# A change to a kernel

A Trainium2 kernel in Tile. Each change is traced through the code before it is run; then its result is given, and at the end why.

## The inputs

From the reference program:

~~~python
D_MODEL = 1024
BATCH = 1
SEQ = 256
DEPTH = 2
N_MIXERS = 2
BLOCK_Q = 128
DA_HEADS = 8
DA_HEAD_DIM = 64
SB_HEADS = 16
SB_HEAD_DIM = 64
REL_BUCKETS = 32
REL_MAX_DIST = 128
MOE_GROUPS = 4
MOE_EXPERTS_PER_GROUP = 8
MOE_TOP_K = 2
MOE_HIDDEN = 512
N_EXPERTS = MOE_GROUPS * MOE_EXPERTS_PER_GROUP
DEEPNORM_ALPHA = (2 * DEPTH) ** 0.25
DEEPNORM_BETA = (8 * DEPTH) ** -0.25
LN_EPS = 1e-5
RMS_EPS = 1e-6
NEG_INF = -1e30
N_DA_LAYERS = (DEPTH + 1) // 2
N_SB_LAYERS = DEPTH // 2
CTX_LEN = 256
GRID_W = 64
EPS = 1e-6
N_MOD = 6
HEAD_DIM = 64
ATTN_WIDTH = D_MODEL // 2
N_HEADS = ATTN_WIDTH // HEAD_DIM
N_KV_HEADS = 2
Q_PER_KV = N_HEADS // N_KV_HEADS
ROPE_THETA = 10000.0
ATTN_BLOCK = 128
SSD_WIDTH = D_MODEL - ATTN_WIDTH
SSD_HEAD_DIM = 64
SSD_HEADS = SSD_WIDTH // SSD_HEAD_DIM
SSD_GROUPS = 2
HEADS_PER_GROUP = SSD_HEADS // SSD_GROUPS
D_STATE = 128
CONV_WIDTH = 5
SSD_CHUNK = 128
D_FF = -(-8 * D_MODEL // (3 * 256)) * 256
Q_DIM = N_HEADS * HEAD_DIM
def setup_inputs(seed=0):
    out = dict(first_inputs(seed))
    for name, value in second_inputs(seed + 1).items():
        if name != "x":
            out[name + "_2"] = value
    return out
def setup_inputs(seed=0):
    import zlib
    import numpy as np
    out = dict(_drawn_inputs(seed))
    spreads = {}
    factors = {'da_lq1': 4.206,
     'da_lk2': 6.759,
     'da_subln_g': 4.682,
     'moe_b_group': 5.202,
     'moe_b_expert': 7.425,
     'norm_mix_post_2': 2.763,
     'norm_ffn_post_2': 2.818,
     'q_norm_2': 8.0,
     'k_norm_2': 8.0,
     'conv_b_2': 4.811,
     'd_skip_2': 3.513,
     'ssd_norm_2': 2.776}
    for name, (base, spread) in spreads.items():
        noise = np.random.default_rng([zlib.crc32(name.encode()), seed]).standard_normal(out[name].shape)
        drawn = base * np.exp(spread * noise) if base else spread * noise
        out[name] = jnp.asarray(drawn.astype(out[name].dtype))
    for name, factor in factors.items():
        out[name] = (out[name] * factor).astype(out[name].dtype)
    return out
~~~

## The kernel

This version passes the check below. Parts that the changes do not touch are left out, as marked.

~~~python
import math
from contextlib import ExitStack, nullcontext
import concourse.bass as bass
from concourse import mybir
F32 = mybir.dt.float32
F32R = mybir.dt.float32r
BF = mybir.dt.bfloat16
I32 = mybir.dt.int32
U32 = mybir.dt.uint32
AF = mybir.ActivationFunctionType
OP = mybir.AluOpType
AX = mybir.AxisListType
# ... lines 13 to 31 left out
class Env:
# ... lines 33 to 36 left out
        tag, bufs = self.psum[name]
# ... lines 38 to 43 left out
    def tmp(self):
        return self.wk.tile([128, 512], F32, name="tmp", tag="tmp", bufs=self.ntmp)
    def hold(self, name):
        return self.wk.tile([128, 512], F32, name=name, tag=name, bufs=self.held[name]) if name in self.held else self.tmp()
class Net:
    def __init__(self, tc, ins, out):
        self.tc, self.nc, self.I, self.out = tc, tc.nc, ins, out
# ... lines 51 to 57 stand in the diff
        kw = {"reuse_waits": "tile"}
        if side is not None:
            kw["side"] = side
        if space is not None:
            kw["space"] = space
        return (stack or self.stack).enter_context(self.tc.tile_pool(name=name, bufs=bufs, **kw))
    def setup(self):
        nc, cp = self.nc, self.consts
        io = cp.tile([128, 128], F32, name="iota_f")
        nc.gpsimd.iota(io, pattern=[[1, 128]], base=0, channel_multiplier=0, allow_small_or_imprecise_dtypes=True)
        pc = cp.tile([128, 1], F32, name="iota_p")
        nc.gpsimd.iota(pc, pattern=[[0, 1]], base=0, channel_multiplier=1, allow_small_or_imprecise_dtypes=True)
        self.iota_f, self.iota_p = io, pc
        self.ident = cp.tile([128, 128], F32, name="ident")
        nc.vector.tensor_scalar(self.ident, io, pc, None, op0=OP.is_equal)
        self.identr = cp.tile([128, 128], F32R, name="identr")
        nc.vector.tensor_copy(self.identr, self.ident)
        self.after = cp.tile([128, 128], BF, name="after")
        nc.vector.tensor_scalar(self.after, io, pc, None, op0=OP.is_gt)
        self.ones_b = cp.tile([128, 128], BF, name="ones_b")
        nc.vector.memset(self.ones_b, 1.0)
        self.ones = cp.tile([128, 128], F32, name="ones")
        nc.vector.memset(self.ones, 1.0)
# ... lines 81 to 89 stand in the diff
        self.nc.gpsimd.dma_start(t, bass.AP(tensor=src.tensor, offset=src.offset, ap=[[0, 128], [1, n]]))
        return t
    def rsqrt_cols(self, out, var, mul, eps, n):
        nc = self.nc
        ins = nc.vector.tensor_scalar(out, var, mul, eps, op0=OP.mult, op1=OP.add).ins
        return ins, nc.gpsimd.tensor_tensor(out=out, in0=out, in1=self.mhalf[:, :n], op=OP.pow).ins
# ... lines 96 to 100 left out
    def split_w(self, pool, w, bufs=3, pairs=False, second=None):
# ... lines 102 to 106 left out
        for k0 in range(0, nk, step):
# ... lines 108 to 117 left out
            else:
                with ExitStack() as es:
                    for ins in behind[k0 // step] if behind else ():
                        es.enter_context(self.tc.issue_after(ins))
                    self.copied = nc.scalar.copy(hi, wk).ins
                    E = second if second is not None and k0 else nc.vector
# ... lines 124 to 128 left out
    def mm3(self, out, lhs, rhs, first, last):
        PE = self.nc.tensor
        (ah, al), (bh, bl) = lhs, rhs
        PE.matmul(out, ah, bh, start=first, stop=False, skip_group_check=True)
        PE.matmul(out, ah, bl, start=False, stop=False, skip_group_check=True)
        return PE.matmul(out, al, bh, start=False, stop=last, skip_group_check=True).ins
    def ln_begin(self, pool, width, name=""):
        n = Env()
        n.st = pool.tile([128, 2, 1024 // width, 6], F32, name="st" + name)
        n.mv = pool.tile([128, 2, 2], F32, name="mv" + name)
        n.rs = pool.tile([128, 2], F32, name="rs" + name)
        n.nm = pool.tile([128, 2], F32, name="nm" + name)
        return n
    def ln_finish(self, n):
        V = self.nc.vector
        for tt in range(2):
            V.bn_aggr(out=n.mv[:, tt], in_=n.st[:, tt])
        n.powed = self.rsqrt_cols(n.rs, n.mv[:, :, 1], 1.0, LN_EPS, 2)[1]
        n.scaled = V.scalar_tensor_tensor(n.nm, n.mv[:, :, 0], -1.0, n.rs, op0=OP.mult, op1=OP.mult).ins
    def ln_row(self, n, x, tt, E):
        if E is self.nc.scalar:
            return E.activation(x[:, tt], x[:, tt], AF.Identity, bias=n.nm[:, tt:tt + 1], scale=n.rs[:, tt:tt + 1])
# ... lines 151 to 166 left out
    def attend(self, l, x, res, cx, lp, norm):
        nc, I = self.nc, self.I
        V, A, PE = nc.vector, nc.scalar, nc.tensor
        nm = "da" if l == 0 else "sb"
        with ExitStack() as es:
            ap = self.pool(f"att{l}", stack=es)
            wk = self.pool(f"attw{l}", 2, stack=es)
            ps = self.pool(f"attp{l}", 1, PSUM, stack=es)
# ... lines 175 to 182 left out
            if norm is None:
# ... lines 184 to 190 left out
            else:
# ... lines 192 to 198 left out
                with self.tc.high_priority():
                    ins = [self.ln_row(norm, x, tt, V).ins for tt in range(2)][1]
                    self.behind = [[[ins], [norm.powed]]]
                    early = self.split_w(wk, self.weights(I[nm + "_wq"][0].rearrange("(p k) n -> p k n", k=8), 8, 0, 256), second=nc.gpsimd)
# ... lines 203 to 214 left out
            def proj_T(w, dst, scale, early=None):
                view = w.rearrange("(p k) n -> p k n", k=8)
                for c in range(4):
                    ws = self.split_w(wk, self.weights(view, 8, c * 256, 256)) if c or early is None else early
# ... lines 219 to 224 left out
                    units("q" if dst is qT else "k", c)
                return last
            def proj_tok(loads, act, done, mid=lambda c: None, early=None):
                for c in range(4):
                    ws = self.split_w(wk, loads(c)) if c or early is None else early
# ... lines 230 to 238 left out
            proj_T(I[nm + "_wq"][0], qT, 1.0 if nm == "da" else 0.125, early)
            last = proj_T(I[nm + "_wk"][0], kT, 1.0)
            if nm == "sb":
                self.table = self.log_exp()
            with self.tc.issue_after(last), self.tc.issue_after(self.halved) if norm is not None else nullcontext():
                wr, sb = self.router(l, lp, wk, ps)
            if cx is not None:
                nc.sync.dma_start(cx, I["ctx_2"][0].rearrange("(t p) d -> p t d", p=128))
                self.transpose_in(ps, cx, 1)
            pre = res.tile([128, 2, 1024], F32, name="pre", tag="xb")
            self.ctx_rms(wk, ps)
            vv = I[nm + "_wv"][0].rearrange("(p k) n -> p k n", k=8)
            proj_tok(lambda c: self.weights(vv, 8, c * 256, 256), (xh, xl),
                     lambda c, p: A.copy(v[:, :, c * 256:(c + 1) * 256], p))
            ov = I[nm + "_wo"][0].rearrange("(k p) n -> p k n", p=128)
            oh = ap.tile([128, 8, 256], F32R, name="oh", tag="hi")
            ol = ap.tile([128, 8, 256], F32R, name="ol", tag="lo")
            stages = (self.diff_heads if nm == "da" else self.stick_heads)(l, ap, wk, ps, qT, kT, v, oh, ol, last)
# ... lines 257 to 269 left out
            def turn(c):
# ... lines 271 to 281 left out
            def done(c, p):
# ... lines 283 to 285 left out
                for tt in range(2):
                    V.bn_stats(out=n.st[:, tt, c], in_=pre[:, tt, cols])
                if c:
                    logits(c - 1)
            proj_tok(lambda c: self.weights(ov, 8, c * 256, 256), (oh, ol), done, lambda c: turn(c - 1) if c else None,
# ... lines 291 to 293 left out
            with self.tc.high_priority():
                turn(3)
# ... lines 296 to 303 left out
    def ctx_rms(self, wk, ps):
        nc, X = self.nc, self.X[1]
        G, PE = nc.gpsimd, nc.tensor
        sums = None
        for k in range(0, 8, 2):
            sq = wk.tile([128, 512], F32, name="sq2", tag="xt")
            x = X[:, k:k + 2].rearrange("p k t -> p (k t)")
            G.tensor_tensor(out=sq, in0=x, in1=x, op=OP.mult)
            if sums is not None:
# ... lines 313 to 320 left out
    def router(self, l, lp, wk, ps):
        nc, I = self.nc, self.I
# ... lines 323 to 333 left out
        for k0 in (0, 4):
# ... lines 335 to 341 left out
            parts.append(t)
# ... lines 343 to 347 left out
    def rel_bias(self, ap, wk, ps):
        nc, I = self.nc, self.I
# ... lines 350 to 361 left out
        bf = self.X[0]
# ... lines 363 to 374 left out
    def diff_heads(self, l, ap, wk, ps, qT, kT, v, oh, ol, behind):
        nc, I = self.nc, self.I
# ... lines 377 to 389 left out
        o = self.X[0].rearrange("p h (t e) -> p t h e", t=2)
        ssq = ap.tile([128, 8, 2], F32, name="ssq")
        def weigh(h, _):
# ... lines 393 to 406 left out
            for c, s in enumerate(ss):
                for qt, cols in blocks:
                    V.tensor_reduce(out=m[:, qt, c:c + 1], in_=s[:, cols], axis=AX.X, op=OP.max, negate=True)
# ... lines 410 to 415 left out
            at = wk.tile([128, 384], F32, name="at", tag="at")
# ... lines 417 to 420 left out
        def turn(h, at):
# ... lines 422 to 446 left out
        return weigh, turn, values, norm
    def stick_heads(self, l, ap, wk, ps, qT, kT, v, oh, ol, behind):
# ... lines 449 to 458 left out
        def fails(j, _):
            out = []
            for c in range(2):
# ... lines 462 to 473 left out
                out.append((s, e))
# ... lines 475 to 497 left out
    def setup2(self):
        nc, cp, I = self.nc, self.consts, self.I
        V = nc.vector
        self.tri = cp.tile([128, 2, 128], F32, name="tri")
        V.tensor_scalar(self.tri[:, 0], self.iota_f, self.iota_p, None, op0=OP.is_ge)
        V.tensor_scalar(self.tri[:, 1], self.iota_f, self.iota_p, None, op0=OP.is_le)
        self.mask = cp.tile([128, 2, 128], BF, name="mask")
        V.tensor_scalar(self.mask, self.tri, 1.0, -NEG, op0=OP.subtract, op1=OP.mult)
        self.identb = cp.tile([128, 128], BF, name="identb")
        V.tensor_copy(self.identb, self.ident)
        self.bo = cp.tile([128, 2], F32, name="bo")
        V.tensor_scalar(self.bo[:, 1:2], self.iota_p, 63.5, None, op0=OP.is_gt)
        V.tensor_scalar(self.bo[:, 0:1], self.iota_p, 63.5, None, op0=OP.is_lt)
        self.cols = cp.tile([128, 2, 180], F32, name="cols2")
        nc.gpsimd.dma_start(self.cols, I["c_cols"].rearrange("l p c -> p l c"))
# ... lines 513 to 520 stand in the diff
            p = ps.tile([128, 2, 256], F32, name="xtp", tag="pj", bufs=2)
            for k in range(2):
                for tt in range(2):
                    nc.tensor.transpose(p[:, k, tt * 128:(tt + 1) * 128], src[:, tt, (k0 + k) * 128:(k0 + k + 1) * 128], self.ident)
            (nc.scalar.copy if k0 % 4 else nc.vector.tensor_copy)(self.X[s][:, k0:k0 + 2], p)
    def mod_units(self, l, c0, c1, part_tile, bank, apart=False):
        nc, I = self.nc, self.I
        V, A, PE = nc.vector, nc.scalar, nc.tensor
        if l + c0 == 0:
            cp = self.consts
            self.sc = cp.tile([128, 8, 32], F32, name="silu_c")
# ... lines 532 to 534 left out
            self.sel = cp.tile([128, 8], F32, name="sel")
            V.tensor_reduce(out=self.sel, in_=self.ident.rearrange("p (g r) -> p r g", g=4)[:, 0:8, :], axis=AX.X, op=OP.add)
        view = I["w_mod_2"][l].rearrange("(k p) n -> p k n", p=128)
        pending = None
        def turn(part, c):
# ... lines 540 to 544 left out
        for c in range(c0, c1):
# ... lines 546 to 552 left out
            if pending is not None:
                turn(*pending)
# ... lines 555 to 561 left out
            if pending is not None and (apart or c == c1 - 1):
                turn(*pending)
                pending = None
            yield
    def env(self, name, stack, psum, ntmp, nsplit, held={}):
        e = Env()
        e.stack, e.name, e.psum = stack, name, psum
        e.hp = self.pool(name + "h", stack=stack)
        e.wk = self.pool(name + "w", 1, stack=stack)
        e.ps = self.pool(name + "p", 1, PSUM, stack=stack)
        e.ntmp, e.nsplit, e.held = ntmp, nsplit, held
        e.other = iter(())
        e.rc = e.first = e.ss = None
        e.behind = e.turned = None
        e.after = (0, 0, 0)
# ... lines 577 to 591 left out
    def block(self, e, b, second=None):
        if e.first is None:
            return self.split_block(e, b, second)
        (made, ws), e.first = e.first, None
        assert made == b
        return ws
    def make_ahead(self, e):
        if e.blocks:
            b = e.blocks.pop(0)
            e.first = b, self.split_block(e, b, e.second if b[0] == "w_in_2" else None)
    def mixer_blocks(self, l, states_only):
        cols = [1792, 1280, 1536] + ([512] if states_only else [2048, 768, 1024, 512, 0, 256])
        return [("w_in_2", l, 0, 8, c) for c in cols] + ([] if states_only else [("w_out_2", l, 0, 8, c) for c in range(0, 1024, 256)])
# ... lines 605 to 639 left out
    def sum_rows(self, ss, sq, first, last):
        for k in range(2):
            for t in range(2):
                ins = self.nc.tensor.matmul(ss[:, t:t + 1], sq[:, k, t * 128:(t + 1) * 128], self.ones[:, 0:1],
                                            start=first and k + t == 0, stop=last and k == 1, skip_group_check=True).ins
# ... lines 645 to 656 left out
    def norm_in(self, e, l, s, gain, scale, shift):
        nc = self.nc
        V, A = nc.vector, nc.scalar
        X, mod = self.X[s], self.mods[l]
# ... lines 661 to 666 left out
        begin = rc is None and ss is None
        after, e.after = e.after, (0, 0, 0)
        with self.tc.high_priority():
            if begin:
                ss = e.bank("ss", [128, 4])
                sq = [e.tmp().rearrange("p (k t) -> p k t", k=2) for _ in range(4)]
                for i in range(4):
                    squared = A.activation(sq[i], X[:, 2 * i:2 * i + 2], AF.Square).ins
# ... lines 675 to 677 left out
                with self.tc.issue_after(e.turned) if e.turned is not None else nullcontext():
# ... lines 679 to 681 left out
            if rc is None:
# ... lines 683 to 686 left out
        if e.behind is not None:
# ... lines 688 to 691 left out
        for k in range(0, 8, 2):
            t = e.tmp().rearrange("p (k t) -> p k t", k=2)
            for j in range(2):
                sh = mod[:, shift + k + j, s:s + 1]
                V.scalar_tensor_tensor(t[:, j], X[:, k + j], a[:, k + j:k + j + 1], rb, op0=OP.mult, op1=OP.mult)
# ... lines 697 to 703 left out
    def post_norm(self, e, s, m, ss, fills=None):
        V = self.nc.vector
        X = self.X[s]
# ... lines 707 to 710 left out
        if e.ahead:
            b = e.ahead.pop(0)
            e.first = b, self.split_block(e, b, e.second if b[0] == "w_in_2" else None)
        with self.tc.high_priority():
            rb, ins = self.on_rows(e, self.rstd(e, ss, D))
            ts = [e.tmp().rearrange("p (k t) -> p k t", k=2) for _ in range(4)]
            scaled = lambda i: V.tensor_tensor(out=ts[i], in0=m[:, 2 * i:2 * i + 2], in1=rb[:, None, :].to_broadcast([128, 2, 256]),
                                               op=OP.mult)
            added = lambda i, E: E.tensor_tensor(out=X[:, 2 * i:2 * i + 2], in0=X[:, 2 * i:2 * i + 2], in1=ts[i], op=OP.add)
# ... lines 720 to 726 left out
            if fills:
                e.ss = e.bank("ss", [128, 4])
                for i in (0, 2, 1, 3):
                    squared = self.nc.scalar.activation(ts[i], X[:, 2 * i:2 * i + 2], AF.Square).ins
# ... lines 731 to 740 left out
    def ffn(self, l, s, e, spans, m):
        nc, I = self.nc, self.I
        V, A = nc.vector, nc.scalar
        fh = self.norm_in(e, l, s, 64, 32, 24)
        pa = None
        most = max(b - a for a, b in spans)
        with ExitStack() as es:
            fp = self.pool(e.name + f"f{l}", stack=es)
            if m is None:
                m = fp.tile([128, 8, 256], F32, name="m2")
            for f0, f1 in spans:
                first, final = f0 == 0, f1 == 22
                ah = fp.tile([128, most, 256], F32R, name="ah", tag="ah")
                al = fp.tile([128, most, 256], F32R, name="al", tag="al")
                for c in range(f0 // 2, f1 // 2):
                    p = self.gemm2(e, ("w_gate_2", l, 0, 8, c * 256), fh, late=s + c == 0)
                    t = e.tmp().rearrange("p (k t) -> p k t", k=2)
                    A.activation(t, p, AF.Silu)
                    if pa is None:
                        pa = self.out_gain(e, l, s, 72, 40)
                    yield
                    p = self.gemm2(e, ("w_up_2", l, 0, 8, c * 256), fh)
                    V.tensor_tensor(out=t, in0=t, in1=p, op=OP.mult)
                    fi = slice(2 * c - f0, 2 * c - f0 + 2)
                    A.copy(ah[:, fi], t)
                    V.tensor_tensor(out=al[:, fi], in0=t, in1=f(ah[:, fi]), op=OP.subtract)
                    yield
                ss = None
                for c in range(4):
                    p = e.bank("acc", [128, 2, 256])
                    for k0 in range(f0, f1, 8):
                        nk = min(8, f1 - k0)
                        ws = self.block(e, ("w_down_2", l, k0, nk, c * 256))
                        for k in range(nk):
                            i = k0 + k - f0
                            for j in range(2):
                                cs = slice(j * 128, (j + 1) * 128)
                                self.mm3(p[:, j], (ws[k][0][:, cs], ws[k][1][:, cs]), (ah[:, i], al[:, i]), i + j == 0, i == f1 - f0 - 1)
# ... lines 779 to 783 left out
                    if not first:
# ... lines 785 to 788 left out
                    if final:
                        if ss is None:
                            ss = e.bank("ss", [128, 4])
                        ins = self.add_squares(e.tmp(), ss, src, 2 * c, c == 3)
# ... lines 793 to 796 left out
    def mixer(self, l, s, e, m, states_only=False):
        nc, I = self.nc, self.I
        V, A, PE, G = nc.vector, nc.scalar, nc.tensor, nc.gpsimd
        col, kept, lag = self.cols[:, l], self.kept[l], s == 0
        live = []
        def advance(g):
            return next(g, live) is not live
        def tick():
            live[:] = [g for g in live if advance(g)]
        def spawn(g):
            if lag:
                if advance(g):
                    live.append(g)
# ... lines 810 to 814 left out
        mp = self.pool(e.name + f"m{l}", stack=ms)
        wdt = mp.tile([128, 8, 32], F32, name="wdt")
        G.memset(wdt, 0.0)
        nc.scalar.dma_start(wdt[:, :, 0:8], wv[:, :, 2304:2312])
        rows = mp.tile([128, 552], F32, name="rows2")
        rsrc = I["c_rows"][l]
        nc.gpsimd.dma_start(rows, bass.AP(tensor=rsrc.tensor, offset=rsrc.offset, ap=[[0, 128], [1, 552]]))
        if s == 0:
            rot = mp.tile([128, 128], F32, name="rot")
            nc.gpsimd.dma_start(rot, I["c_rot"])
            rope = e.tmp().rearrange("p (s t) -> p s t", s=2)
            nc.gpsimd.dma_start(rope, I["c_rope"].rearrange("s p t -> p s t"))
        h = self.norm_in(e, l, s, 48, 8, 0)
        if s == 0:
            cw = mp.tile([128, 2, 2, 256], F32, name="cw")
# ... lines 830 to 835 left out
        dt = mp.tile([128, 2, 2, 8], F32, name="dt")
        dab = mp.tile([128, 2, 2, 8], F32, name="dab")
        na = mp.tile([128, 16], F32, name="nega")
        da = mp.tile([128, 2, 2, 8], F32, name="da")
        nac = mp.tile([128, 2, 2, 8], F32, name="nac")
        eac = mp.tile([128, 2, 2, 8], F32, name="eac")
        cdec = mp.tile([128, 2, 2, 8], F32, name="cdec")
        dte = mp.tile([128, 2, 2, 8], F32, name="dte")
        exps = []
        def steps():
# ... lines 846 to 852 left out
            part = e.tmp()[:, :256]
# ... lines 854 to 869 left out
            cum = e.bank("sm", [128, 2, 2, 2, 8])
            for d in range(2):
                PE.matmul(cum[:, 0, d], tri[:, d], da[:, d], start=True, stop=True, skip_group_check=True)
            PE.matmul(cum[:, 1], self.ones, da, start=True, stop=True, skip_group_check=True)
            V.tensor_scalar(nac, cum[:, 0], -1.0, None, op0=OP.mult)
            A.activation(eac, cum[:, 0], AF.Exp)
            A.activation(cdec, cum[:, 1], AF.Exp)
# ... lines 877 to 885 stand in the diff
                raw = e.tmp().rearrange("p (k t) -> p k t", k=2)
                A.copy(raw, p)
            for j in range(2):
                ci = c0 + j
                t = e.tmp()[:, :256]
                if lag:
# ... lines 892 to 901 left out
            if dst is None:
# ... lines 903 to 909 left out
        def heads(raw, out, i, J):
            n = J * 256
            sq = e.tmp()[:, :n].rearrange("p (j t) -> p j t", j=J)
# ... lines 913 to 920 left out
            rx = e.tmp()[:, :n].rearrange("p (t c d) -> p t c d", c=2, d=64)
# ... lines 922 to 935 left out
            t2 = e.tmp()[:, :n].rearrange("p (j t) -> p j t", j=J)
# ... lines 937 to 942 left out
        yield from spawn(conv(4, p, BT, Bt))
        yield
        for c in range(2):
            xc = e.tmp().rearrange("p (k t) -> p k t", k=2)
            p = self.gemm2(e, w_in(1280 + 256 * c), h, second=e.second)
            tick()
            yield from spawn(conv(2 * c, p, xc, xs[:, :, c * 256:(c + 1) * 256].rearrange("p t (j d) -> p t j d", j=2)))
            yield
        if not states_only:
# ... lines 952 to 957 left out
        if not states_only:
# ... lines 959 to 964 left out
        def scan():
            if not states_only:
                GT = mp.tile([128, 2, 2, 128], F32, name="GT")
# ... lines 968 to 973 left out
                y = self.X[0][:, 0:4].rearrange("p (t k) c -> p t (k c)", t=2) if s else mp.tile([128, 2, 512], F32, name="y")
                for t in range(2):
                    V.tensor_tensor(out=heads8(y[:, t]), in0=heads8(xs[:, t]),
                                    in1=rows[:, 32:40][:, :, None].to_broadcast([128, 8, 64]), op=OP.mult)
                yield
            sts = [None if s else kept["st"][d] for d in range(2)]
            def weigh(d, t, g):
# ... lines 981 to 986 left out
                dec = e.tmp().rearrange("p (h i) -> p h i", h=4)
# ... lines 988 to 992 left out
            def carried(d, t):
# ... lines 994 to 997 left out
                ye = e.tmp()
                V.tensor_tensor(out=heads8(ye), in0=heads8(yi), in1=eac[:, d, t][:, :, None].to_broadcast([128, 8, 64]), op=OP.mult)
                V.tensor_tensor(out=y[:, t], in0=y[:, t], in1=ye, op=OP.add)
            def own(box, d, t, g, dec, xdt):
                if g == 0:
                    box.append(e.bank("y", [128, 512]))
# ... lines 1004 to 1010 left out
            def state(d, t, xdt):
                xde = e.tmp()
                V.tensor_tensor(out=heads8(xde), in0=heads8(xdt), in1=dte[:, d, t][:, :, None].to_broadcast([128, 8, 64]), op=OP.mult)
                sp = e.bank("yi", [128, 512])
                for g in range(2):
                    PE.matmul(sp[:, g * 256:(g + 1) * 256], Bt[:, t, g], xde[:, g * 256:(g + 1) * 256], start=True, stop=True,
                              skip_group_check=True)
                st = sts[d]
                ns = kept["st"][d] if s else e.wk.tile([128, 512], F32, name="st", tag="st", bufs=2)
                if st is None:
                    V.tensor_copy(ns, sp)
                else:
                    V.tensor_tensor(out=heads8(ns), in0=heads8(st), in1=cdec[:, d, t][:, :, None].to_broadcast([128, 8, 64]), op=OP.mult)
# ... lines 1024 to 1026 left out
            for i in range(2):
                for d in range(2):
                    t = i if d == 0 else 1 - i
                    xdt = e.hold("xdt")
                    V.tensor_tensor(out=heads8(xdt), in0=heads8(xs[:, t]), in1=dt[:, t, d][:, :, None].to_broadcast([128, 8, 64]),
                                    op=OP.mult)
                    keep = i == 0 or s == 1
                    if states_only:
# ... lines 1035 to 1038 left out
                    for g in range(2):
                        dec = weigh(d, t, g)
                        if late is not None:
                            late()
                        if g == 0 and sts[d] is not None:
# ... lines 1044 to 1053 left out
            if states_only:
                return
            if late is not None:
                late()
            yss = mp.tile([128, 2], F32, name="yss")
            for t in range(2):
                V.tensor_tensor(out=y[:, t], in0=y[:, t], in1=zs[:, t], op=OP.mult)
                sq = e.tmp()
                A.activation(sq, y[:, t], AF.Square, accum_out=yss[:, t:t + 1])
            yrc = mp.tile([128, 2], F32, name="yrc")
# ... lines 1064 to 1072 left out
        if not states_only:
            zs = self.X[0][:, 4:8].rearrange("p (t k) c -> p t (k c)", t=2) if s else mp.tile([128, 2, 512], F32, name="zs")
# ... lines 1075 to 1086 left out
        if s:
            kn, v = kept["kn"], kept["v"]
        else:
            kn = mp.tile([128, 256], F32, name="kn")
            v = mp.tile([128, 2, 128], F32, name="v")
# ... lines 1092 to 1104 left out
        yield from spawn(heads(kraw, kn[:, None, :], 1, 1))
        yield
        if not states_only:
            if lag:
                yield from spawn(scan())
            qn = mp.tile([128, 4, 256], F32, name="qn")
# ... lines 1111 to 1119 left out
        if states_only:
# ... lines 1121 to 1125 left out
        keys = [(kn, v)] if s else [(kept["kn"], kept["v"]), (kn, v)]
        nk = 256 * len(keys)
        on = mp.tile([128, 2, 512], F32, name="on", tag="bc" if s else "on")
        sums = [e.wk.tile([128, 8], F32, name="zz", tag="zz", bufs=2) for _ in range(2)]
        outs = {}
        def weigh(n):
# ... lines 1132 to 1140 left out
            for c in range(2):
                V.tensor_reduce(out=mm_[:, c:c + 1], in_=ss_[c], axis=AX.X, op=OP.max, negate=True)
                V.tensor_scalar(mm_[:, c:c + 1], mm_[:, c:c + 1], 0.125, None, op0=OP.mult)
                p = e.tmp()[:, :nk]
                A.activation(p, ss_[c], AF.Exp, bias=mm_[:, c:c + 1], scale=0.125, accum_out=sums[qt][:, j + 4 * c:j + 4 * c + 1])
                ps_.append(p)
            return ps_
        def turn(n, ps_):
            pTs = []
            for c in range(2):
# ... lines 1151 to 1153 left out
                pT = e.tmp()[:, :nk]
                (A.copy if c else V.tensor_copy)(pT, tp)
                pTs.append(pT)
# ... lines 1157 to 1174 left out
        stages = (weigh, turn, values)
# ... lines 1176 to 1194 left out
        if m is None:
            m = mp.tile([128, 8, 256], F32, name="m1")
        ss = None
        for c in range(4):
            p = self.gemm2(e, ("w_out_2", l, 0, 8, c * 256), (ch, cl), order=(4, 5, 6, 7, 0, 1, 2, 3))
            if ss is None:
                ss = e.bank("ss", [128, 4])
            ins = self.add_squares(e.tmp(), ss, p, 2 * c, c == 3)
# ... lines 1203 to 1207 left out
    def route(self, l, logit, rp, es):
        nc, I = self.nc, self.I
# ... lines 1210 to 1218 left out
        if True:
            tp = self.pool(f"route{l}", stack=es)
            ps = self.pool(f"routep{l}", 1, PSUM, stack=es)
            def misc(n=512, name="misc"):
                return ps.tile([128, n], F32, name=name, tag="t", bufs=2)
            most = tp.tile([1, 4], F32, name="most")
            for i, n in enumerate((5.0, 2.0, 1.0, 0.0)):
                V.memset(most[:, i:i + 1], n)
# ... lines 1227 to 1285 left out
            V.tensor_tensor(out=over, in0=over, in1=most, op=OP.is_gt)
            V.tensor_reduce(out=r.flag, in_=over, axis=AX.X, op=OP.max)
# ... lines 1288 to 1305 left out
    def slots(self, r, rp, fast):
        V = self.nc.vector
        ntiles = 10 if fast else 18
        base = rp.tile([128, 32], F32, name="base")
        cand = rp.tile([128, 32], F32, name="cand")
        if fast:
# ... lines 1312 to 1320 left out
        slot = rp.tile([128, 2, 32], F32, name="slot")
# ... lines 1322 to 1324 left out
        for j in range(2):
            V.tensor_tensor(out=junk, in0=r.oh[:, j], in1=slot, op=OP.mult)
            V.tensor_reduce(out=cols[:, j, :], in_=junk, axis=AX.X, op=OP.add)
# ... lines 1328 to 1333 left out
        return sc
    def experts(self, l, r, xh, xl, y, norm, fast, bg):
        nc, I = self.nc, self.I
        V, A, PE = nc.vector, nc.scalar, nc.tensor
        nm = f"moe{l}{'f' if fast else 'g'}"
        with ExitStack() as es:
            rp = self.pool(nm + "r", stack=es)
# ... lines 1341 to 1346 stand in the diff
            def make_rows():
                for j in range(4):
                    p = ps.tile([128, 256], F32, name="rowp", tag="t", bufs=1)
                    for tt in range(2):
                        PE.matmul(p[:, tt * 128:(tt + 1) * 128], cols[:, j, tt:tt + 1].to_broadcast([128, 128]), self.ident,
                                  start=True, stop=True, skip_group_check=True)
                    if j < 2:
# ... lines 1354 to 1381 left out
            if fast:
                units = [quad(4, 8), single(0, 0), quad(5, 12), strips(1, 1, 1, 1, 5), quad(6, 16), pair(2, 2),
                         quad(7, 20), strips(3, 4, 4, 6, 7), quad(8, 24), quad(9, 28)]
            else:
                units = [quad(14, 16), ([0, 1], [(0, 0, 128)]), quad(15, 20), ([2, 3], [(1, 0, 128)]), quad(16, 24),
                         ([4, 5], [(2, 0, 128)]), quad(17, 28), single(6, 3), pair(10, 7), single(7, 4), pair(11, 9),
                         single(8, 5), pair(12, 11), strips(9, 6, 6, 6, 15), pair(13, 13)]
            nh = 2 if fast else 4
# ... lines 1390 to 1396 stand in the diff
                xg = wk.tile([128, 8, 128], F32, name="xg", tag="xg", bufs=2 if fast else 3)
                for k0 in range(0, 8, 4):
                    p = ps.tile([128, 512], F32, name="xgp", tag="o", bufs=no)
                    for k in range(4):
                        o = p[:, k * 128:(k + 1) * 128]
                        for i, (tt, part) in enumerate(((0, xh), (0, xl), (1, xh), (1, xl))):
# ... lines 1403 to 1407 left out
            def together(products):
                first = products[0]().ins
                with self.tc.issue_after(first):
                    for product in products[1:]:
                        product()
                return first
            def up(u, xgs, view):
# ... lines 1415 to 1418 left out
                for k0 in range(0, 8, nr):
                    cs = load(view, ranks, slice(k0, k0 + nr), HID)
                    first = together([lambda i=i, q=q, k=k, o=o, n=n: PE.matmul(
                        hs[i][o:o + n], xgs[i][:, k0 + q, o:o + n], cs[k][:, q, :], start=k0 + q == 0, stop=k0 + q == 7,
                        skip_group_check=True) for i in range(len(ts)) for q in range(nr) for k, o, n in reversed(parts)])
                    step(first, len(ranks))
                return hs
            def act(h1, h3):
                g = wk.tile([128, HID], F32, name="g", tag="g", bufs=1 if fast else 2)
                A.activation(g, h1, AF.Silu)
                V.tensor_tensor(out=g, in0=g, in1=h3, op=OP.mult)
                return g
            def down(u, gs_, final):
                ts, parts = u
                gTs, Ss, gates = [], [], []
                for t, g in zip(ts, gs_):
# ... lines 1435 to 1444 stand in the diff
                    V.scalar_tensor_tensor(St, rows[:, 1], b, tmp, op0=OP.is_equal, op1=OP.add)
                    gc = wk.tile([128, 3], F32, name="gc", tag="gc")
                    for j in range(2):
                        tj = wk.tile([128, 256], F32, name="tj", tag="tmp", bufs=1)
                        V.scalar_tensor_tensor(tj, rows[:, j], b, rows[:, 2 + j], op0=OP.is_equal, op1=OP.mult,
                                               accum_out=gc[:, j:j + 1])
                    V.tensor_tensor(out=gc[:, 2:3], in0=gc[:, 0:1], in1=gc[:, 1:2], op=OP.add)
                    Ss.append(St)
                    gates.append(gc[:, 2:3])
# ... lines 1454 to 1456 left out
                for j0 in range(0, 4, nr):
                    cs = load(w2v, ranks, slice(j0, j0 + nr), D)
                    first = together([lambda i=i, j=j, dh=dh, k=k, o=o, n=n: PE.matmul(
# ... lines 1460 to 1462 left out
                    step(first, len(ranks))
                for dh, os_ in enumerate(os2):
                    ds_ = slice(dh * 512, (dh + 1) * 512)
                    for i, o_ in enumerate(os_):
                        oh_ = wk.tile([128, 512], F32R, name="oh_", tag="oh_", bufs=1 if fast else 2)
                        ol_ = wk.tile([128, 512], F32R, name="ol_", tag="ol_", bufs=1 if fast else 2)
                        A.activation(oh_, o_, AF.Copy, scale=gates[i])
                        V.scalar_tensor_tensor(ol_, o_, gates[i], f(oh_), op0=OP.mult, op1=OP.subtract)
                        for tt in range(2):
# ... lines 1472 to 1476 left out
                            if final and i == len(os_) - 1:
                                V.bn_stats(out=norm.st[:, tt, dh], in_=ys)
            xgs = [gather(t) for t in units[0][0]]
            for i, u in enumerate(units):
                h1 = up(u, xgs, w1v)
                if i == 0:
                    make_rows()
                h3 = up(u, xgs, w3v)
                gs_ = [act(a, b) for a, b in zip(h1, h3)]
                if i + 1 < len(units):
# ... lines 1487 to 1492 stand in the diff
           "y": ("y", 1), "ss": ("y", 1), "sm": ("sm", 1), "o": ("sm", 1), "mo": ("ar", 1), "pj": ("s", 2)}
def build(tc, ins, out):
    net = Net(tc, ins, out)
    nc = tc.nc
    V, A, PE = nc.vector, nc.scalar, nc.tensor
# ... lines 1498 to 1509 stand in the diff
            for l in range(2):
                with ExitStack() as es:
                    with ExitStack() as right:
                        lp = net.pool(f"ln{l}", stack=right, side="right")
                        x1, norm, logit = net.attend(l, x, res, cx if l == 0 else None, lp, fnorm)
                        lr = net.pool(f"lnr{l}", stack=right, side="right")
# ... lines 1516 to 1518 left out
                        mp = net.pool(f"moe{l}", stack=es)
                        rs = ExitStack()
                        with rs:
                            with tc.high_priority():
                                r = net.route(l, logit, mp, rs)
                            mt, mps = net.pool(f"rmod{l}", 2, stack=rs), net.pool(f"rmodp{l}", 2, PSUM, stack=rs)
# ... lines 1525 to 1534 left out
                                    net.ln_row(norm, x1, tt, A)
                                net.ln_apply(x1, *rows, (nc.gpsimd, nc.gpsimd, V, V))
                    xh = mp.tile([128, 2, 8, 128], F32R, name="xh")
                    xl = mp.tile([128, 2, 8, 128], F32R, name="xl")
                    for tt in (1, 0):
                        src = x1[:, tt, :].rearrange("t (p k) -> t k p", k=8)
                        A.copy(xh[:, tt], src)
# ... lines 1542 to 1548 stand in the diff
                        net.make_ahead(e)
                        if l == 0:
                            yield from net.mixer(0, 1, e, m)
                        else:
                            yield from net.ffn(0, 1, e, spans, m)
                            yield from net.mixer(1, 1, e, None, states_only=True)
                    def beside(es):
                        e = net.env(f"c{l}", es, M_BANKS, 5, 2)
# ... lines 1557 to 1560 left out
                        def step(first, n=0):
                            if first is not None:
                                done[0] += total * share[n] / (12.0 * (2 * share[2] + share[3] + 6 * share[4]))
                            while first is None or done[0] > 0.0:
                                traced = nc.cur_bb.bb.instructions
                                at = traced[-1]
                                with tc.issue_after(first) if first is not None else nullcontext():
                                    if next(gen, gen) is gen:
                                        return
                                for i in reversed(traced):
                                    if i is at:
# ... lines 1572 to 1577 left out
                        net.experts(l, r, xh, xl, y, fnorm, True, beside)
                    with cmp.Else():
                        net.experts(l, r, xh, xl, y, fnorm, False, lambda es: lambda first, n=0: None)
                        with ExitStack() as es2:
                            e = net.env(f"d{l}", es2, T_BANKS, 6, 2)
                            e.rc = net.rc
                            for _ in ctx_pass(e):
# ... lines 1585 to 1591 stand in the diff
            def whole(k, p):
                V.tensor_scalar(net.X[0][:, k], p, g[:, k:k + 1], b[:, k:k + 1], op0=OP.mult, op1=OP.add)
            e.fill(2)
            with tc.high_priority():
                for tt in range(2):
                    net.ln_row(fnorm, x, tt, V)
                e.turned = net.turned(lambda i: e.bank("acc" if i < 3 else "s", [128, 2, 256]), lambda tt, k: x[:, tt, k * 128:(k + 1) * 128],
# ... lines 1599 to 1609 left out
        with tc.tile_pool(name="ops", bufs=4, space=PSUM) as ps:
            for tt in range(2):
                for k0 in range(0, 8, 4):
                    p = ps.tile([128, 512], F32, name="otp", tag="tp")
                    for k in range(4):
                        PE.transpose(p[:, k * 128:(k + 1) * 128], net.X[0][:, k0 + k, tt * 128:(tt + 1) * 128], net.ident)
                    (A.copy if k0 else V.tensor_copy)(o[:, tt, k0 * 128:(k0 + 4) * 128], p)
                    nc.sync.dma_start(out[0, tt * 128:(tt + 1) * 128, k0 * 128:(k0 + 4) * 128], o[:, tt, k0 * 128:(k0 + 4) * 128])
def shape_constants():
# ... lines 1619 to 1633 left out
    rope = np.stack([np.tile(np.cos(ang).T, (4, 1)), np.tile(np.sin(ang).T, (4, 1))]).astype(np.float32)
# ... lines 1635 to 1640 left out
def side_by_side(v):
    import numpy as np
    cols, rows = [], []
    for l in range(2):
# ... lines 1645 to 1653 left out
        cols.append(np.concatenate(parts, axis=1))
        rows.append(np.concatenate([v[n][l] for n in ("dt_bias_fwd_2", "dt_bias_bwd_2", "a_log_fwd_2", "a_log_bwd_2",
                                                      "d_skip_2", "ssd_norm_2")]))
    return {"c_cols": np.ascontiguousarray(np.stack(cols)), "c_rows": np.ascontiguousarray(np.stack(rows))}
# ... lines 1658 to 1681 left out
~~~

## The check

Each version is built for the chip and then run in the instruction-level simulator with its race detector on. The run must end, and the outputs must be finite and agree with the reference within bounds. A version can fail by a data race, a semaphore race, a deadlock, NaN or inf, wrong values, a read of memory that it has not written, or a refusal by the build. The simulator fills memory that was never written with NaN and refuses most reads of bytes that still belong to an earlier tile. Tile gives a tile its slot at its first write; tiles of one tag take their slots in the order in which the code first writes them, while other ready work may be reordered; a deadlock over slots is found when the kernel is built. The race detector takes semaphore waits and drains, with what follows from them, as order. Queue order serves between TensorE's matmuls and transposes, except in the row-tile case below; on another engine it does not order a compute instruction's write after an earlier compute instruction's read, whatever the distance. It also counts as data races, when nothing orders them, two engines on one PSUM bank and 32-partition quadrant, reads included; two matmuls from different row tiles of one tiling mode into one bank and quadrant; and two Pool instructions in which different Q7 cores both read or both write the same 16 partitions, the cores being counted from each operand's start partition. A wait on an engine's compute instruction covers its earlier compute instructions. Most reads of SBUF or PSUM bytes last written under another tensor's name are refused, padding included.

## Change 1, to the kernel above

~~~diff
--- before.py
+++ after.py
@@ -51,7 +51,7 @@
         self.stack = ExitStack()
         self.consts = self.pool("consts")
         self.wch = self.pool("wch", 4)
-        self.more = None
+        self.ring = [(self.wch, "wch")]
         self.turn = 0
         self.behind = []
     def pool(self, name, bufs=1, space=None, stack=None, side=None):
@@ -81,9 +81,9 @@
         self.mhalf = cp.tile([128, 64], F32, name="mhalf")
         nc.vector.memset(self.mhalf, -0.5)
     def chunk(self):
-        self.turn = (self.turn + 1) % 3
-        p = self.more if self.more is not None and self.turn == 0 else self.wch
-        return p.tile([128, 2048], F32, name="wch", tag="wch")
+        self.turn += 1
+        pool, tag = self.ring[self.turn % len(self.ring)]
+        return pool.tile([128, 2048], F32, name="wch", tag=tag)
     def row(self, pool, src, name):
         n = src.shape[-1]
         t = pool.tile([128, n], F32, name=name)
@@ -513,8 +513,12 @@
         self.rc = cp.tile([128, 2], F32, name="rcx")
         self.mods = [cp.tile([128, 48, 2], F32, name=f"mod{l}") for l in range(2)]
         self.X = [cp.tile([128, 8, 256], F32, name=f"X{s}") for s in range(2)]
-        self.kept = [{"kn": cp.tile([128, 256], F32, name=f"kn{l}"), "v": cp.tile([128, 2, 128], F32, name=f"v{l}"),
-                      "st": [cp.tile([128, 512], F32, name=f"st{l}{d}") for d in range(2)]} for l in range(2)]
+        self.kept = []
+        for l in range(2):
+            kv = cp.tile([128, 2, 256], F32, name=f"kv{l}")
+            st = cp.tile([128, 2, 512], F32, name=f"states{l}")
+            self.kept.append({"kv": kv, "kn": kv[:, 0], "v": kv[:, 1].rearrange("p (t e) -> p t e", t=2), "both": st,
+                              "st": [st[:, d] for d in range(2)]})
     def transpose_in(self, ps, src, s):
         nc = self.nc
         for k0 in range(0, 8, 2):
@@ -877,9 +881,12 @@
             V.tensor_tensor(out=dte, in0=cum[:, 1], in1=nac, op=OP.add)
             exps.append(A.activation(dte, dte, AF.Exp).ins)
         bc = mp.tile([128, 2, 2, 256], F32, name="bc", tag="bc")
+        xs = self.kept[1]["both"] if s and not states_only else mp.tile([128, 2, 512], F32, name="xs")
         BT, CT = bc[:, 0], bc[:, 1]
-        Bt = mp.tile([128, 2, 2, 128], F32, name="Bt")
-        xs = mp.tile([128, 2, 512], F32, name="xs")
+        if s and not states_only:
+            Bt = self.kept[1]["kv"].rearrange("p t (g n) -> p t g n", g=2)
+        else:
+            Bt = mp.tile([128, 2, 2, 128], F32, name="Bt")
         def conv(c0, p, out, dst):
             raw = p
             if lag:
@@ -1341,6 +1348,10 @@
             wk = self.pool(nm + "w", 2, stack=es)
             ps = self.pool(nm + "p", 1, PSUM, stack=es)
             step = bg(es)
+            usual = self.ring
+            if fast:
+                deep = self.pool(nm + "d", 1, stack=es)
+                self.ring = usual + [(deep, "d"), (self.res, "xb")]
             sc = r.sc if fast else self.slots(r, rp, False)
             cols = r.cols
             rows = rp.tile([128, 4, 256], F32, name="rows")
@@ -1390,7 +1401,7 @@
             no = 1 if fast else 2
             def gather(t):
                 P = wk.tile([128, 2, 128], F32R, name="P", tag="P", bufs=1)
-                eq = wk.tile([128, 2, 128], F32, name="eq", tag="eq", bufs=1)
+                eq = wk.tile([128, 2, 128], F32, name="eq", tag="tmp", bufs=1)
                 for tt in range(2):
                     V.tensor_scalar(eq[:, tt], self.iota_f, sc[:, 0, tt, t:t + 1], None, op0=OP.is_equal)
                     V.scalar_tensor_tensor(P[:, tt], self.iota_f, sc[:, 1, tt, t:t + 1], eq[:, tt], op0=OP.is_equal, op1=OP.add)
@@ -1435,10 +1446,10 @@
                     p = ps.tile([128, 512], F32, name="gtp", tag="t", bufs=1)
                     for j in range(4):
                         PE.transpose(p[:, j * 128:(j + 1) * 128], g.rearrange("s (p j) -> s j p", j=4)[:, j], self.ident)
-                    gT = wk.tile([128, 4, 128], F32, name="gT", tag="gT")
+                    gT = wk.tile([128, 4, 128], F32, name="gT", tag="gT", bufs=1 if fast else 2)
                     V.tensor_copy(gT, p.rearrange("p (j s) -> p j s", j=4))
                     gTs.append(gT)
-                    St = wk.tile([128, 256], F32R, name="St", tag="St")
+                    St = wk.tile([128, 256], F32R, name="St", tag="St", bufs=1 if fast else 2)
                     tmp = wk.tile([128, 256], F32, name="tmp", tag="tmp", bufs=1)
                     b = 128.0 * t
                     V.tensor_scalar(tmp, rows[:, 0], b, None, op0=OP.is_equal)
@@ -1487,6 +1498,7 @@
                     xgs = [gather(t) for t in units[i + 1][0]]
                 down(u, gs_, i == len(units) - 1)
             step(None)
+            self.ring = usual
 M_BANKS = {"acc": ("acc", 2), "tr": ("acc", 2), "tp": ("acc", 2), "s": ("acc", 2), "ar": ("acc", 2), "y": ("acc", 2), "yi": ("acc", 2),
            "sm": ("sm", 1), "ss": ("sm", 1), "hs": ("sm", 1), "o": ("sm", 1)}
 T_BANKS = {"acc": ("acc", 3), "tp": ("acc", 3), "yi": ("acc", 3), "s": ("s", 2), "hs": ("s", 2), "ar": ("ar", 1), "tr": ("ar", 1),
@@ -1498,12 +1510,13 @@
     with net.stack:
         tail = ExitStack()
         with ExitStack() as first:
-            res = net.pool("res", stack=first, side="right")
+            res = net.res = net.pool("res", stack=first, side="right")
             x = res.tile([128, 2, 1024], F32, name="x", tag="xa")
             for tt in range(2):
                 nc.sync.dma_start(x[:, tt], ins["x"][0, tt * 128:(tt + 1) * 128, :])
             cx = res.tile([128, 2, 1024], F32, name="cx", tag="xb")
-            net.more = net.pool("wchm", 2, stack=first, side="right")
+            more = net.pool("wchm", 1, stack=first, side="right")
+            net.ring = [(net.wch, "wch")] * 4 + [(more, "m0"), (more, "m1")]
             net.setup()
             net.setup2()
             fnorm = None
@@ -1542,7 +1555,7 @@
                         (nc.gpsimd if tt else V).tensor_tensor(out=xl[:, tt], in0=src, in1=f(xh[:, tt]), op=OP.subtract)
                     y = res.tile([128, 2, 1024], F32, name="y", tag="xa")
                     A.activation(y, x1, AF.Copy, scale=ALPHA)
-                    m = res.tile([128, 8, 256], F32, name="m", tag="xb")
+                    m = net.X[0]
                     def ctx_pass(e):
                         spans = ((0, 8), (8, 16), (16, 22))
                         e.blocks = net.ffn_blocks(0, spans) + net.mixer_blocks(1, True) if l else net.mixer_blocks(0, False)
@@ -1585,7 +1598,7 @@
                                 pass
                 net.ln_finish(fnorm)
                 x = y
-            net.more = None
+            net.ring = [(net.wch, "wch")]
             e = net.env("t", tail, T_BANKS, 12, 4, {"raw": 3, "xdt": 2})
             e.other = net.mod_units(1, 8, 24, e.tmp, lambda n: e.bank(n, [128, 512]), True)
             g, b = (net.cols[:, 1, 164 + 8 * i:172 + 8 * i] for i in range(2))
~~~

### Trace

1. Hunks in order.
 - `__init__`/`chunk`: `self.more` and the mod-3 turn become `self.ring`, a list of (pool, tag).
 - `setup2`: `kn`/`v` become views of `kv{l}`, and the two `st` become views of `states{l}`.
 - `mixer`: with `s and not states_only`, `xs` is `kept[1]["both"]` and `Bt` a view of `kept[1]["kv"]`.
 - `experts`: the fast version adds pool `deep` (one 8 KiB slot) and lends tag `xb` of `res` to the ring; the ring is restored after `step(None)`.
 - `gather`: `eq` goes to tag `tmp`, bufs 1.
 - `down`: `gT` and `St` have bufs 1 when fast.
 - `build`: `net.res`; `more` with tags `m0`, `m1`; `m = net.X[0]`; the ring is reset for the tail.

2. Ring arithmetic. The main ring is `[(net.wch, "wch")] * 4 + [(more, "m0"), (more, "m1")]`, length 6: four turns on a tag with 4 slots, one each on two tags with 1 slot. The fast ring has length 8: four `wch`, `m0`, `m1`, `d`, `xb`. With turn 8, 9, 10, 11 the entries are `wch`; 12 and 13 are `m0`, `m1`; 14 `d`; 15 `xb`; 16 is `wch` again. Any eight successive chunks thus have eight slots between them, where the old code had six. On a ring switch the index jumps, for example turn 11 of length 6 is `m1` and turn 12 of length 8 is entry 4, `m0`; a slot repeated early only waits for its earlier reader. Could such a wait close a cycle? The visible users load a group of chunks, use it and go on, so a wait points to earlier code; the group size inside `load` is left out. Before the first ring of six, the ring is `[(self.wch, "wch")]`, so a chunk then is valid too. In the tail it is that again, with 4 slots, as `net.more = None` gave.

3. Who owns `xb` when a chunk takes it? `cx` and `pre` have it earlier, and `m` had it during the experts. Now `m` is elsewhere. If `pre` is what `attend` returns as `x1`, its last readers printed are `A.copy(xh[:, tt], src)`, the subtraction into `xl`, and `A.activation(y, x1, AF.Copy, scale=ALPHA)`, all before `experts`. `experts` gets `xh, xl, y`, not `x1`. A chunk's first write therefore waits on finished reads that do not depend on it. Layer 1's `pre` comes after `self.ring = usual` and waits for the last chunk's matmul or split. Sizes match: 2048 × 4 and 2 × 1024 × 4 are both 8192 bytes. `y` is in `xa`, apart. The Else branch keeps `usual`; slots of outer pools taken inside a branch already occur through `wch`.

4. Does `deep` break the nesting of pools? It opens after `step = bg(es)` on the same `es`. `ctx_pass` is a generator, so its body, with `make_ahead` and the pools of `mixer` and `ffn`, runs only at `next(gen, gen)` inside `step`. Lines 1557 to 1560 are left out, so whether one advance happens in `beside` is not shown. `step(None)` exhausts the generator before `es` closes, so pools opened later close first.

5. `m = net.X[0]`. In layer 0, `mixer(0, 1, e, m)` also uses `X[0][:, 0:4]` for `y` and `X[0][:, 4:8]` for `zs`. Is `y` overwritten while needed? `m` is filled from the `w_out_2` products, whose operand `(ch, cl)` is made from the normalised `y` and `on`. Each product sums over all eight k, so its result exists only after every `ch` part exists, and those need `y` and `zs` read. For c = 0 the write covers `m[:, 0:2]`, for c = 3 `m[:, 6:8]`; both follow. `post_norm` reads `m` and adds into `X[1]`, another tile. Earlier users, `bf` and `o`, belong to layer 0's `attend`, before routing.

6. In layer 1, `ffn(0, 1, e, spans, m)` keeps partial sums in `X[0]` over spans (0,8), (8,16), (16,22). The printed norm works on `self.X[s]` with s = 1, and the mixer that follows is `states_only`, so it takes neither the `y` nor the `zs` view. The tail's `whole` writes `X[0]` afterwards; Tile orders it after the reads. The first span writes with `first` true and the later ones add, so no unwritten byte is needed.

7. Borrowed `kept[1]`. For l = 0, s = 1, `xs` is [128, 2, 512] on `states1` and `Bt` [128, 2, 2, 128] on `kv1`: 2 × 256 splits into 2 × 2 × 128 correctly. This call saves results in `kept[0]`, from `kept = self.kept[l]`, so `ns` and `xs` are distinct. In `mixer(1, 1, ..., states_only=True)` the condition is false, and fresh `mp` tiles serve; that call writes `kept[1]` results afresh. For the tail, s = 0 gives fresh tiles too. The layer 0 scratch is dead by then, and names remain `kv1` and `states1`, so the refusal of another name's bytes does not arise. The second state step reads `st` and writes the same `kept["st"][d]`, as the shape before did.

8. New views: `kv[:, 0]` is [128, 256]; `kv[:, 1]` splits to [128, 2, 128]; `st[:, d]` is [128, 512]. Every one keeps partitions in dim 0, as the Trainium skill's page on SBUF demands. Indexing such a slice with `None`, as in `kn[:, None, :]`, has the same form as `eac[:, d, t][:, :, None]`. All remain F32.

9. Tag `tmp`. `eq` is [128, 2, 128] F32, 1 KiB, like `tmp` and `tj`. Life of `eq`: written by `tensor_scalar`, read by the two operations into `P`, then dead. `P` waits only for matmuls of the preceding gather. Order per unit: `eq` for unit i+1, then in `down(i)` `tmp`, `tj`, `tj`. `St` reads `tmp` before the first `tj` write. Could `eq` block on `tmp` while `tmp` waits for `eq`? No: each release lies before the next first write in code order.

10. `gT` and `St` with one slot. With two tiles in a unit, the loop over `dh` would come back to the first `St` after using the second, so both would be needed at once and the second would likely hang. The fast units name tiles 4, 0, 5, 1, 6, 2, 7, 3, 8, 9, ten in all as `ntiles = 10`, and `g` already has `bufs=1 if fast` while `gs_` holds every tile's `g` until `down`. So each fast unit has one tile. For unit 1, `gT` waits for unit 0's down matmuls, earlier work. The two-tile units `[0, 1]`, `[2, 3]`, `[4, 5]` are in the general version, with 2 slots.

11. Space. `kept` is unchanged (2 KiB + 4 KiB per layer) and `more` is still 16 KiB. The fast version gains 8192 bytes and loses 1024 (`eq`), 2048 (`gT`), 1024 (`St`): +4096. Layer 0's mixer drops a further 6144, net −2048. Layer 1 is +4096 bytes beside `ffn` (`ah` and `al`, 8192 each) or the states-only mixer. The total cannot be formed; if layer 0's mixer was the peak, growth in layer 1 is covered.

12. Weighing. No ordering fault, unwritten read or shape error appears. The riskiest new access is the weight chunk in `xb`; it closes on the `A.activation(y, x1, ...)` line being the last printed `x1` use. Remaining doubt lies in layer 1's space and left-out users of `X[0]`. The forecast is a pass.

Verdict before the run: it passes the check (chance of passing: 80 in 100).

### Result

The version passed the check.

## Why change 1 passed

A near version deadlocked:

~~~text
DeadlockException: Deadlock detected!
Tile st0_1999 (needed by I-6519, InstBNStats from kernel.py::1493) is waiting for a slot of tag 'st0' (without tag= or offset=, a tile's tag is its name) of pool 'consts' (bufs=1); all of that tag's slots are held by st0_105.
If the tiles on a line above must be live at the same time, raise bufs= for their tag or give some of them another tag.
  line 1695, in kernel: with _tile.TileContext(nc, schedule_with_timeline_sim=True) as tc:
~~~

From that version to this one (the hunks that bear on the fault; 5 others are left out):

~~~diff
--- before.py
+++ after.py
@@ -517,5 +517,5 @@
         for l in range(2):
             kv = cp.tile([128, 2, 256], F32, name=f"kv{l}")
-            st = cp.tile([128, 2, 512], F32, name=f"st{l}")
+            st = cp.tile([128, 2, 512], F32, name=f"states{l}")
             self.kept.append({"kv": kv, "kn": kv[:, 0], "v": kv[:, 1].rearrange("p (t e) -> p t e", t=2), "both": st,
                               "st": [st[:, d] for d in range(2)]})
~~~

The riskiest spot is a name. By the message, "without tag= or offset=, a tile's tag is its name", and `consts` has one slot per tag. `setup2` now puts both states of a layer in one tile of `consts`. The near version called it `f"st{l}"`, so layer 0's had tag `st0`. `ln_begin` names its statistics `"st" + name`, a tile that `bn_stats` writes. There `st0_1999`, needed by `I-6519` (`InstBNStats`), waited for the slot held by `st0_105`, likely the state tile. That the norm was made in `consts` with name "0" follows from the message; the call is left out.

`kept[0]["st"]` is filled by the context pass of layer 0 and stays wanted by the later `mixer`, whose line is `sts = [None if s else kept["st"][d] for d in range(2)]`. Likely that use lay behind the statistics, so the slot could not be freed. The older names `f"st{l}{d}"` gave st00, st01, st10 and st11, which cannot equal `st0`.

Here `name=f"states{l}"` gives a tag of its own, so the two tiles no longer share a slot. The build deadlock left no program, so the other lines that differ from the near version were not run there.

On a chip. No chip run of this version is shown, and a pass in the simulator leaves that open.

The trace in hindsight. The forecast was right, but no step compared tile names inside `consts`, the point where the near version broke. Step 8 checked the shapes of the new views, not the tag of their tile.

Step 11 is false in "if layer 0's mixer was the peak, growth in layer 1 is covered": layer 0 falls by 2048 bytes and layer 1 rises by 4096, so that needs layer 1 to have had room beforehand. Its sums recount correctly.

Steps 3, 4 and 5 rested partly on left-out lines: what `attend` returns, the first advance in `beside`, and the making of `ch`. The pass settles space, pool nesting, the `xb` loan, `X[0]` as `m`, and the single `gT` and `St` slots for this check.

To carry over. When a change merges or renames untagged tiles in a pool with one slot per tag, compare each new name with every name built by concatenation in that pool, such as `"st" + name`, and ask whether the earlier tile is still wanted.
